# A change to a kernel

A Trainium2 kernel in raw Bass. Each change is traced through the code before it is run; then its result is given, and at the end why.

## The inputs

From the reference program:

~~~python
D_MODEL = 1024
BATCH = 1
SEQ = 256
DEPTH = 2
PLE_DIM = 256
MLA_HEADS = 8
MLA_NOPE = 64
MLA_ROPE = 32
MLA_V = 64
MLA_QK = MLA_NOPE + MLA_ROPE
MLA_Q_LORA = 384
MLA_KV_LORA = 128
ROPE_THETA = 10000.0
Q_BLOCK = 128
FNET_GROUPS = 4
GQA_Q_HEADS = 8
GQA_KV_HEADS = 2
GQA_GROUP = GQA_Q_HEADS // GQA_KV_HEADS
GQA_HEAD_DIM = 64
WINDOW = 128
WIN_BLOCK = 128
FFN_DIM = -(-8 * D_MODEL // (3 * 256)) * 256
RMS_EPS = 1e-6
IN_SPLITS = (MLA_Q_LORA, MLA_KV_LORA, MLA_ROPE,
             GQA_Q_HEADS * GQA_HEAD_DIM, GQA_KV_HEADS * GQA_HEAD_DIM, GQA_KV_HEADS * GQA_HEAD_DIM,
             D_MODEL, D_MODEL, D_MODEL)
IN_COLS = sum(IN_SPLITS)
N_HEADS = 16
HEAD_DIM = 64
ATTN_DIM = N_HEADS * HEAD_DIM
ROT_DIM = HEAD_DIM // 4
ROPE_THETA_2 = 500000.0
D_FF = 2816
FFN_RESIDUAL_WEIGHT = 0.5
N_A_LAYERS = DEPTH // 2
N_B_LAYERS = DEPTH - N_A_LAYERS
DILATION_PAIRS = ((128, 1), (512, 4), (2048, 16))
MOBA_BLOCK = 256
MOBA_TOPK = 3
MOBA_Q_CHUNK = 32
def setup_inputs(seed=0):
    out = dict(first_inputs(seed))
    for name, value in second_inputs(seed + 1).items():
        if name != "x":
            out[name + "_2"] = value
    return out
def setup_inputs(seed=0):
    import zlib
    import numpy as np
    out = dict(_drawn_inputs(seed))
    spreads = {}
    factors = {'mla_q_norm': 3.635,
     'gqa_sink': 5.743,
     'ffn1_norm_2': 8.0,
     'mix_norm_2': 8.0,
     'ffn2_norm_2': 8.0,
     'kv_norm_2': 8.0,
     'final_norm_2': 2.727}
    for name, (base, spread) in spreads.items():
        noise = np.random.default_rng([zlib.crc32(name.encode()), seed]).standard_normal(out[name].shape)
        drawn = base * np.exp(spread * noise) if base else spread * noise
        out[name] = __import__('jax').numpy.asarray(drawn.astype(out[name].dtype))
    for name, factor in factors.items():
        out[name] = (out[name] * factor).astype(out[name].dtype)
    return out
~~~

## The kernel

This version passes the check below. Parts that the changes do not touch are left out, as marked.

~~~python
import math
from contextlib import ExitStack
import numpy as np
import concourse.bass as bass
from concourse import mybir
P = 128
S = 256
T = S // P
D = 1024
DT = D // P
DEPTH = 2
PLE = 256
# ... lines 13 to 27 left out
FFN = 2816
CH = 256
NCH = FFN // CH
H2, HD2, ROT = 16, 64, 16
# ... lines 32 to 47 left out
UNITS_FFN = 3 * NCH
SPIN = "va"
def runs(*parts):
    return "".join(k * n for k, n in parts)
HALF1 = runs(("v", 6), ("a", 4), ("a", 2), ("v", 12), ("a", 4), ("v", 4), ("a", 2), ("v", 2),
# ... lines 53 to 59 stand in the diff
    0, 4, 6, 8, 10, 14, 18, 34, 36, 40, 44, 66)
TURN_FFN2 = ("v", 4 + 2 * NCH)
TURN2 = runs(TURN_FFN2, ("v", 4), ("a", 4), ("v", 4), ("a", 16), TURN_FFN2, ("v", 4),
             TURN_FFN2, ("v", 4), ("v", 4), ("a", 4), ("a", 16), TURN_FFN2)
SCORE1 = runs(("a", H1), ("v", H1))
SCORE2 = runs(("v", 2 * H2))
CLASSES = {
    "half": (HALF1, HALF2),
    "turn": (TURN1, TURN2),
    "score": (SCORE1, SCORE2),
    "gu": ("v" * (2 * NCH), "v" * (2 * NCH * 4)),
    "pair": ("v" * H1, "v" * H2),
# ... lines 72 to 74 left out
AHEAD_ONE, AHEAD_TWO = 6, 3
BASE = 1
BY_DMA = ("landed", "gain_in", "aux_in")
PER_LAYER = dict(
    landed=32 * UNITS1 // SLOTS, hi=UNITS1, lo=UNITS1,
    half_done=len(HALF1), turn_done=len(TURN1), score_done=2 * H1, gu_done=2 * NCH, pair_done=H1,
    half_hi=3 * FGROUPS, turn_hi=TURN1.count("v") - 6, pair_hi=H1,
    squared=14, inverse=14, gain_in=48, aux_in=32, silu=2 * NCH,
    h_ready=6, c_ready=2, x_ready=6, e_ready=2, merged=2,
    q_ready=1, k_ready=1, kc_ready=1, shift=2 * H1, expd=H1, probs=2 * H1, alibi=H1,
# ... lines 85 to 89 left out
PER_CHUNK = dict(landed=32, hi=3, lo=3, used=2, gu_done=2, gu_read_v=2, turn_done=2, turn_hi=2,
                 turn_read_v=2, silu=2)
def unit_ends():
# ... lines 93 to 98 left out
    def wide(units, hf):
        return [*plain(units - 1), ("half_done", hf + 2)]
    def ffn(gu, hf):
        out = [*plain(1), ("gu_done", gu + 2)]
        for c in range(1, NCH):
            out += [*plain(1), ("gu_done", gu + 2 * c + 2), *plain(1)]
        return [*out, ("half_done", hf + 2)]
# ... lines 106 to 112 left out
    for units, hf in ((4, HF_GA), (2, HF_BA), (4, HF_GC), (2, HF_BC),
                      (4, HF_OUT), (1, HF_PROJ)):
        one += wide(units, hf)
    one += ffn(0, HF_DOWN) + wide(4, HF_PG)
    assert len(one) == UNITS1
    per_layer, used = used, 0
# ... lines 119 to 126 stand in the diff
    def __init__(self):
        self.layer = None
        self.chunk = None
    def at(self, name, n):
# ... lines 131 to 142 left out
    def read(self, cls, k):
        one, two = CLASSES[cls]
        if self.layer is None and k >= 0:
            return two[k], f"{cls}_read_{two[k]}", two[: k + 1].count(two[k])
# ... lines 147 to 157 left out
def two_blocks(nc, A, out):
    ctx = ExitStack()
    with ctx:
# ... lines 161 to 170 left out
        act_hi = sb("act_hi", [P, DT, S], F32R)
        act_lo = sb("act_lo", [P, DT, S], F32R)
# ... lines 173 to 218 left out
        with block2:
            def b2(name, shape, dt=F32):
                return block2.enter_context(nc.sbuf_tensor(name, shape, dt))
            q2 = b2("q2", [P, T, D])
            k2 = b2("k2", [P, T, D])
            v2 = b2("v2", [P, T, D])
            qT2 = b2("qT2", [P, H2 // 2, S])
            kT2 = b2("kT2", [P, H2 // 2, S])
            o2_hi = b2("o2_hi", [P, DT, S], F32R)
            o2_lo = b2("o2_lo", [P, DT, S], F32R)
# ... lines 229 to 260 left out
        def _(sp):
            w = Place()
            def load(u, parts):
                sp.wait_ge(sem("lo"), w.at("lo", u - SLOTS + 1))
                assert len(parts) == 2
                for dst, src in parts:
                    sp.dma_start(dst, src).then_inc(landed[u % SLOTS], 16)
# ... lines 268 to 270 left out
            def wide(u, name, li, k0, n0=0):
                v = u_view(raw, u, 2, D)
                load(u, [(v[:, k:k + 1, :], block(name, li, k0 + k, 1, n0, D)) for k in range(2)])
            def ffn_units(u, names, li):
# ... lines 275 to 294 left out
                with sp.Fori(0, NCH - 3) as i:
# ... lines 296 to 301 left out
                gu(last, 0, (NCH - 1) * CH)
                gu(last + 1, 4, (NCH - 1) * CH)
                down(last + 2, (NCH - 2) * CH)
                down(last + 3, (NCH - 1) * CH)
            sp.dma_start(xs[:, :, :], A["x"][0, :, :].rearrange("(t p) n -> p t n", p=P)).then_inc(s_in["x"], 16)
            with sp.Fori(0, DEPTH) as li:
# ... lines 308 to 328 left out
                for u0, g0, br, name, tiles in ((U_GATE_A, 0, U_BR_A, "w_branch_a", 4),
                                                (U_GATE_C, 2, U_BR_C, "w_branch_c", 4)):
                    for j in range(4):
                        wide(u0 + j, "w_in", li, 2 * j, Z_SMALL + g0 * D)
                    for j in range(tiles // 2):
                        wide(br + j, name, li, 2 * j)
                for j in range(4):
                    wide(U_OUT + j, "w_out", li, 2 * j)
                wide(U_PROJ, "w_ple_proj", li, 0)
                ffn_units(U_FFN, ("w_ffn_gate", "w_ffn_up", "w_ffn_down"), li)
                for j in range(4):
                    wide(U_PGATE + j, "w_ple_gate", li, 2 * j)
# ... lines 341 to 346 left out
            for n in range(3):
                for j in range(4):
                    wide(u + j, "a_w_qkv_2", 0, 2 * j, n * D)
                u += 4
            for j in range(4):
                wide(u + j, "a_w_o_2", 0, 2 * j)
# ... lines 353 to 370 stand in the diff
                sp.dma_start(out[0, t * P:(t + 1) * P, :], ht[:, t, :]).then_inc(s_in["out"], 16)
            sp.wait_ge(s_in["out"], 16 * T)
        @blk.tensor
        def _(pe):
# ... lines 375 to 378 left out
            def was_read(cls, k):
                _, name, n = w.read(cls, k)
                pe.wait_ge(sem(name), w.at(name, n))
            def unit_there(u):
                pe.wait_ge(sem("lo"), w.at("lo", u + 1))
            def product(outs, hi, lo, whs, wls, start, stop):
                for o, a in zip(outs, whs):
                    nc.tensor.matmul(o, hi, a, start=start, stop=False)
                for o, a in zip(outs, wls):
                    nc.tensor.matmul(o, hi, a, start=False, stop=False)
                for o, a in zip(outs, whs):
                    last = nc.tensor.matmul(o, lo, a, start=False, stop=stop)
                return last
            def turn(k, src, n, rows=P, dst=None):
                free_before("turn", k)
# ... lines 394 to 397 left out
            def stay_warm(k, n):
                free_before("turn", k)
                for _ in range(n):
                    nc.tensor.transpose(ps[:, 2 + k % 2, 0:P], ident[:, :], ident[:, :])
            def rows(k, name, n, src=None, ahead=AHEAD_TWO):
                src = ht if src is None else src
                turned = [False, False]
                def turn_tile(t):
                    if not turned[t]:
                        turned[t] = True
                        pe.wait_ge(sem(name), w.at(name, n + t + 1))
                        for g in range(2):
                            turn(k + 2 * t + g, lambda j: src[:, t, (4 * g + j) * P:(4 * g + j + 1) * P], 4)
                def ready(t, kt):
                    if kt in (0, ahead):
                        turn_tile(0 if (t, kt) == (0, 0) else 1)
                    if kt % 4 == 0:
                        was_read("turn", k + 2 * t + kt // 4)
                return ready, turn_tile
            def wide_job(u, units, hf, hi, lo, ready=None, late=None):
                for j0 in range(0, units, 2):
                    for t in range(T):
                        for j in range(j0, min(j0 + 2, units)):
# ... lines 421 to 424 left out
                            if late and (j, t) == (units - 1, T - 1):
                                late()
                            vh, vl = u_view(whi, u + j, 2, D), u_view(wlo, u + j, 2, D)
                            for k in range(2):
# ... lines 429 to 432 left out
                                last = product(outs, hi[:, kt, t * P:(t + 1) * P], lo[:, kt, t * P:(t + 1) * P],
# ... lines 434 to 440 left out
            def ffn(u, gu, tn, hf, ready):
                def gate_up(u, gu, ready=None):
                    def tile(t):
                        free_before("gu", gu + t)
                        for j in range(2):
# ... lines 446 to 448 left out
                            for k in range(4):
# ... lines 450 to 452 left out
                                last = product([ps[:, t, :]], act_hi[:, kt, t * P:(t + 1) * P],
                                               act_lo[:, kt, t * P:(t + 1) * P],
# ... lines 455 to 459 left out
                def turn_hidden(n, tn, tiles=range(T)):
                    for t in tiles:
                        pe.wait_ge(sem("gu_read_v"), w.at("gu_read_v", n + t + 1))
                        turn(tn + t, lambda j: hid[:, t, j * P:(j + 1) * P], CH // P)
                def down(u, tn, tiles=range(T), start=False, stop=False):
                    unit_there(u)
                    vh, vl = u_view(whi, u, 2, D), u_view(wlo, u, 2, D)
                    for t in tiles:
                        if start:
                            free_before("half", hf + t)
                        was_read("turn", tn + t)
# ... lines 471 to 490 left out
                with pe.Fori(0, NCH - 3) as i:
# ... lines 492 to 494 left out
                u, gu, tn = u + UNITS_FFN - 4, gu + 2 * (NCH - 1), tn + 2 * (NCH - 1)
# ... lines 496 to 498 left out
                down(u + 2, tn - T, tiles=(0,))
                turn_hidden(gu, tn, tiles=(0,))
# ... lines 501 to 504 left out
            def head(i, sc, tn, q, k, v, causal):
# ... lines 506 to 513 left out
                def turn_probs():
                    free_before("turn", tn)
                    pe.wait_ge(sem("probs"), w.at("probs", sc + 1))
# ... lines 517 to 534 left out
            def attend(heads, scored, values):
                n = len(heads)
                for s in range(n):
                    for i in (s, s + 1) if s == 0 else (s + 1,):
                        if scored <= i < n:
                            heads[i][0]()
                    if s == 2:
                        was_read("half", values)
                    if s >= 2:
                        heads[s - 2][2]()
                    if s >= 1:
                        heads[s - 1][1]()
# ... lines 547 to 561 left out
            def layer1():
# ... lines 563 to 642 left out
                pe.wait_ge(sem("q_ready"), w.at("q_ready", 1))
# ... lines 644 to 648 left out
                for t in range(T):
                    for g in range(2):
                        turn(TN_K + 2 * t + g, lambda j: kfull[:, t, 4 * g + j, :], 4, QK)
                for k in (TN_QC + 1, TN_KC + 1, TN_Q + 3, TN_K + 3):
                    was_read("turn", k)
# ... lines 654 to 663 left out
                def half_job(i, hi, lo, tiles=range(T)):
# ... lines 665 to 667 left out
                    for t in tiles:
# ... lines 669 to 671 left out
                        for k in range(4):
                            last = product([ps[:, 4 + 2 * t, :]], hi[:, 4 * j + k, t * P:(t + 1) * P],
                                           lo[:, 4 * j + k, t * P:(t + 1) * P],
# ... lines 675 to 682 left out
                others += [lambda i=i: half_job(i, act_hi, act_lo) for i in range(4)]
                branch = [lambda i=i: half_job(i, four_hi, four_lo) for i in range(4, 7)]
                branch += [lambda t=t: half_job(7, four_hi, four_lo, (t,)) for t in range(T)]
                def first_branch():
                    was_read("half", HF_F + 3 * FGROUPS - 1)
# ... lines 688 to 690 left out
                def after_heads(t, kt):
                    if (t, kt) == (0, 1):
                        heads[-1][2]()
                    if kt == 0:
                        was_read("pair", H1 - T + t)
                wide_job(U_GATE_A, 4, HF_GA, act_hi, act_lo, after_heads)
                wide_job(U_BR_A, 2, HF_BA, co_hi, co_lo)
                wide_job(U_GATE_C, 4, HF_GC, act_hi, act_lo)
                pe.wait_ge(sem("aux_in"), w.at("aux_in", 32))
                for t in range(T):
                    turn(TN_P + t, lambda j: probT[:, 0, t, j * P:(j + 1) * P], PLE // P)
                merged, turn_merged = rows(TN_MERGE, "h_ready", 2)
                wide_job(U_BR_C, 2, HF_BC, oc_hi, oc_lo, late=lambda: turn_merged(0))
                wide_job(U_OUT, 4, HF_OUT, act_hi, act_lo, merged)
                for t in range(T):
                    was_read("turn", TN_P + t)
                wide_job(U_PROJ, 1, HF_PROJ, hid_hi, hid_lo)
                ffn(U_FFN, 0, TN_HID, HF_DOWN, rows(TN_FFN, "h_ready", 4, ahead=AHEAD_ONE)[0])
                stay_warm(TN_PLE, WARM_SHORT)
                wide_job(U_PGATE, 4, HF_PG, act_hi, act_lo, rows(TN_PLE, "x_ready", 2, xs)[0])
# ... lines 711 to 719 left out
            def h_rows(ahead=AHEAD_TWO):
                nonlocal tn, hr
                hr += 2
                tn += 4
                return rows(tn - 4, "h_ready", hr - 2, ahead=ahead)[0]
            def ffn_here():
                nonlocal u, gu, tn, hf
                ready = h_rows(AHEAD_ONE)
                ffn(u, gu, tn, hf, ready)
                u, gu, tn, hf = u + UNITS_FFN, gu + 2 * NCH, tn + 2 * NCH, hf + 2
                if tn < len(TURN2):
                    stay_warm(tn, WARM_SHORT)
            def wide_here(hi, lo, ready=None):
                nonlocal u, hf
                wide_job(u, 4, hf, hi, lo, ready)
                u, hf = u + 4, hf + 2
            def head_turner(name, n, src):
# ... lines 737 to 739 left out
                def turn_heads(e):
# ... lines 741 to 743 left out
                    turn(base + e, lambda j: src[:, t, (4 * g + j) * P:(4 * g + j + 1) * P], 4)
                return turn_heads, base + 3
            def beside(steps, ready=None):
                def call(t, kt):
                    if ready is not None:
                        ready(t, kt)
                    if (t, kt) in steps:
                        steps[t, kt]()
                return call
            def heads_here(sc):
                nonlocal tn
                heads = []
                for i in range(H2):
                    part = slice(HD2 * (i % 2), HD2 * (i % 2 + 1))
                    heads.append(head(i, sc + i, tn + i, halves2(qT2[part, i // 2, :]), kT2[part, i // 2, :],
                                      v2[:, :, i * HD2:(i + 1) * HD2], True))
                tn += H2
                return heads
            def output_job(heads, pair):
# ... lines 763 to 765 left out
                wide_here(o2_hi, o2_lo, beside({
                    (0, 0): lambda: was_read("pair", pair - 1), (0, 1): last_turn, (0, 2): heads[-1][2],
                    (1, 0): lambda: was_read("pair", pair)}))
            ffn_here()
            wide_here(act_hi, act_lo, h_rows())
            turn_q, last_q = head_turner("q_ready", 1, q2)
            wide_here(act_hi, act_lo, beside({(0, 4 + e): lambda e=e: turn_q(e) for e in range(4)}))
            turn_k, last_k = head_turner("k_ready", 1, k2)
            heads = heads_here(0)
            def first_score():
                for k in (last_q - 1, last_q, last_k - 1, last_k):
                    was_read("turn", k)
                heads[0][0]()
            steps = {(0, 4 + e): lambda e=e: turn_k(e) for e in range(4)}
            steps.update({(1, 5): first_score, (1, 6): heads[1][0]})
            wide_here(act_hi, act_lo, beside(steps))
# ... lines 782 to 801 stand in the diff
            return n % PER_LAYER["squared"] if w.layer is not None else n
        def soft_of(i):
            return [soft[:, n, i % 4, :] for n in range(5)]
        @blk.scalar
        def _(act):
            w = Place()
            done = [0]
            def split(n):
                for _ in range(n):
                    u = done[0]
                    if w.layer is None and u == len(ENDS2):
                        return
                    act.wait_ge(landed[u % SLOTS], w.at(f"landed{u % SLOTS}", 32 * (u // SLOTS + 1)))
                    if not at_start:
                        name, k = w.end_of(u - SLOTS)
                        act.wait_ge(sem(name), w.at(name, k))
                    words = unit_words(u) if w.layer is not None else UW
                    nc.scalar.activation(whi[:, u % SLOTS, 0:words], raw[:, u % SLOTS, 0:words], ACT.Copy)\
                        .then_inc(sem("hi"), 1)
                    done[0] += 1
            def turned_hi(k, dst, n=4):
                act.wait_ge(sem("turn_done"), w.at("turn_done", k + 1))
                nc.scalar.activation(dst, ps[:, 2 + k % 2, 0:n * P].rearrange("p (j c) -> p j c", j=n),
                                     ACT.Copy).then_inc(sem("turn_hi"), 1)
            def turned_copy(k, dst, n=4, rows=P):
# ... lines 827 to 836 stand in the diff
                return ps[:, 4 + 2 * (hf % 2):4 + 2 * (hf % 2) + banks, :].rearrange("p b n -> p (b n)")
            def square(n, src):
                words = src.shape[-1]
                act.wait_ge(sem("squared"), w.at("squared", n))
                nc.scalar.activation(junk[:, 0:words], src, ACT.Square, scale=float(words) ** -0.5,
                                     accum_out=stat[:, stat_of(w, n), 0:1])\
                    .then_inc(sem("squared"), 1)
            def ffn(gu, tn, silu_n):
                def silu(gu, t, tn=None):
                    act.wait_ge(sem("gu_done"), w.at("gu_done", gu + t + 1))
                    if tn is not None:
                        act.wait_ge(sem("turn_done"), w.at("turn_done", tn + t + 1))
                    nc.scalar.activation(hid[:, t, :], ps[:, t, 0:CH], ACT.Silu).then_inc(sem("silu"), 1)
                def hidden_hi(tn, tiles=range(T)):
                    for t in tiles:
                        turned_hi(tn + t, hid_hi[:, :, t * P:(t + 1) * P], CH // P)
                def chunk(gu, tn):
                    silu(gu, 0, tn)
                    hidden_hi(tn)
                    split(1)
                    silu(gu, 1, tn)
                    split(2)
                silu(gu, 0)
                split(1)
                silu(gu, 1)
                split(1)
                chunk(gu + 2, tn)
                with act.Fori(0, NCH - 3) as i:
                    w.chunk = i
                    chunk(gu + 4, tn + 2)
                w.chunk = None
                done[0] += 3 * (NCH - 4)
                last = NCH - 1
                gu, tn = gu + 2 * last, tn + 2 * last
                hidden_hi(tn - T)
                silu(gu, 0, tn - T)
                hidden_hi(tn, (0,))
                split(1)
                silu(gu, 1, tn - T)
                split(1)
                hidden_hi(tn, (1,))
                split(1)
            def exps(i, scale=None, sink_h=None, causal=False):
                _, nm, sm, _, es = soft_of(i)
                if causal:
                    _, name, k = w.read("score", i)
                    act.wait_ge(sem(name), w.at(name, k))
                else:
                    act.wait_ge(sem("shift"), w.at("shift", i + 1))
                if sink_h is not None:
                    nc.scalar.activation(es, nm, ACT.Exp, bias=sink[:, sink_h:sink_h + 1])
                for t in range(T):
                    cols = (t + 1) * P if causal else S
                    src = prob[:, i % PROBS, t, 0:cols] if scale is None else ps[:, i % 2, t * S:t * S + cols]
                    last = nc.scalar.activation(prob[:, i % PROBS, t, 0:cols], src, ACT.Exp, bias=nm[:, t:t + 1],
                                                scale=scale or (-1.0 if causal else 1.0),
                                                accum_out=sm[:, t:t + 1])
                last.then_inc(sem("expd" if scale is None else "score_read_a"), 1)
            def probs_turned(sc, tn, causal):
                act.wait_ge(sem("turn_done"), w.at("turn_done", tn + 1))
                bank = ps[:, 2 + tn % 2, :].rearrange("p (k n) -> p k n", k=T)
                if causal:
                    nc.scalar.activation(probT[:, sc % 2, 0, :], bank[:, 0, :], ACT.Copy)
                    nc.scalar.activation(probT[:, sc % 2, 1, P:S], bank[:, 1, P:S], ACT.Copy)\
                        .then_inc(sem("turn_read_a"), 1)
                else:
                    nc.scalar.activation(probT[:, sc % 2, :, :], bank, ACT.Copy).then_inc(sem("turn_read_a"), 1)
            def pair_hi(pair, dst):
                act.wait_ge(sem("pair_done"), w.at("pair_done", pair + 1))
                nc.scalar.activation(dst, ps[:, 5 + 2 * (pair % 2), 0:S], ACT.Copy).then_inc(sem("pair_hi"), 1)
            def layer1():
                turned_rows_hi(TN_MIX, (1,))
# ... lines 909 to 914 left out
                for t in range(T):
                    turned_hi(TN_C + t, co_hi[:, :, t * P:(t + 1) * P])
# ... lines 917 to 950 left out
                def head_exps(i):
                    if i < H1:
                        exps(i, scale=float(QK) ** -0.5)
                    elif i < heads:
                        exps(i, sink_h=i - H1)
# ... lines 956 to 995 left out
                for t in range(T):
                    turned_hi(TN_P + t, hid_hi[:, :, t * P:(t + 1) * P], PLE // P)
                split(1)
                turned_rows_hi(TN_MERGE, (0,))
                split(1)
                turned_rows_hi(TN_MERGE, (1,))
# ... lines 1002 to 1019 left out
                turned_rows_hi(TN_FFN, (0,))
                copy_proj(1)
                split(1)
                turned_rows_hi(TN_FFN, (1,))
                ffn(0, TN_HID, 0)
                square_half(10, HF_DOWN)
                square_half(11, HF_DOWN + 1)
                turned_rows_hi(TN_PLE, (0,))
                split(1)
                turned_rows_hi(TN_PLE, (1,))
# ... lines 1030 to 1043 left out
                turned_rows_hi(len(TURN1) + TN_MIX, (0,))
# ... lines 1045 to 1058 left out
            turned_rows_hi(TN_MIX, (0,))
# ... lines 1060 to 1067 left out
                assert done[0] == UNITS1 + SLOTS, done
            w.layer = None
            done[0] = SLOTS
            sq, tn, hf, gu, hv = T, 0, 0, 0, 0
# ... lines 1072 to 1085 stand in the diff
                        square_tile(hv - T, t)
                    sq += T
            def ffn_here():
                nonlocal tn, hf, gu, hv
                ffn(gu, tn, 0)
                tn, hf, gu, hv = tn + 2 * NCH, hf + T, gu + 2 * NCH, hv + T
            def copy_out(dst, early=None, between=None, late=False):
                nonlocal hf
                split(1)
                if early is not None:
                    early()
                split(1)
                for t in range(T):
                    if t == 1 and between is not None:
                        between()
                    half_there(hf + t)
                    nc.scalar.activation(dst[:, t, :], half_bank(hf + t, 2), ACT.Copy)\
                        .then_inc(sem("half_read_a"), 1)
                    if between is None and (t == 0 or not late):
                        split(1)
                hf += T
            def turn_queries():
                nonlocal tn
                for t in range(T):
                    for g in range(2):
                        turned_copy(tn + 2 * t + g, qT2[:, 4 * g:4 * g + 4, t * P:(t + 1) * P])
                tn += 4
            def attend(sc, first=0):
                nonlocal tn
                for s in range(first, H2 + 2):
                    if s < H2:
                        exps(sc + s, causal=True)
                    if s >= 2 and s % 2:
                        pair = (s - 2) // 2
                        pair_hi((sc // 2) + pair, o2_hi[:, pair, :])
                    if 1 <= s <= H2:
                        probs_turned(sc + s - 1, tn + s - 1, True)
                tn += H2
            turned_rows_hi(tn, (1,))
            tn += 4
            ffn_here()
            next_rows()
# ... lines 1128 to 1145 stand in the diff
            tn += 4
            ffn_here()
# ... lines 1148 to 1156 stand in the diff
            for t in range(T):
                square_tile(hv - T, t)
        @blk.vector
        def _(dve):
# ... lines 1161 to 1167 left out
            def split(n):
                for _ in range(n):
                    u = done[0]
                    if w.layer is None and u == len(ENDS2):
                        return
                    dve.wait_ge(sem("hi"), w.at("hi", u + 1))
                    words = unit_words(u) if w.layer is not None else UW
                    nc.vector.tensor_tensor(wlo[:, u % SLOTS, 0:words], raw[:, u % SLOTS, 0:words],
                                            whi[:, u % SLOTS, 0:words].bitcast(F32), ALU.subtract)\
                        .then_inc(sem("lo"), 1)
                    done[0] += 1
            def rest(dst, src, hi):
                return nc.vector.tensor_tensor(dst, src, hi.bitcast(F32), ALU.subtract)
            hi_n = [0]
            def turned_lo(k, dst, hi, n=4):
                hi_n[0] += 1
                dve.wait_ge(sem("turn_hi"), w.at("turn_hi", hi_n[0]))
                rest(dst, ps[:, 2 + k % 2, 0:n * P].rearrange("p (j c) -> p j c", j=n), hi)\
                    .then_inc(sem("turn_read_v"), 1)
            def turned_copy(k, dst, n=4, rows=P):
# ... lines 1188 to 1198 stand in the diff
                return ps[:, 4 + 2 * (hf % 2):4 + 2 * (hf % 2) + banks, :].rearrange("p b n -> p (b n)")
            def scaled(n, g, dst, src, cols=None):
                dve.wait_ge(sem("inverse"), w.at("inverse", n + 1))
                dve.wait_ge(sem(f"gain_in{g % 2}"), w.at(f"gain_in{g % 2}", 16 * (g // 2 + 1)))
                row = gains[:, g % 2, :] if cols is None else gains[:, g % 2, cols[0]:cols[1]]
                return nc.vector.scalar_tensor_tensor(dst, src, stat[:, stat_of(w, n), 1:2], row,
                                                      ALU.mult, ALU.mult)
            def ffn(gu, tn):
                def times_up(gu, t):
                    dve.wait_ge(sem("silu"), w.at("silu", gu + t + 1))
                    nc.vector.tensor_tensor(hid[:, t, :], hid[:, t, :], ps[:, t, CH:2 * CH], ALU.mult)\
                        .then_inc(sem("gu_read_v"), 1)
                def hidden_lo(tn, tiles=range(T)):
                    for t in tiles:
                        at = (slice(None), slice(None), slice(t * P, (t + 1) * P))
                        turned_lo(tn + t, hid_lo[at], hid_hi[at], CH // P)
                def chunk(gu, tn):
                    times_up(gu, 0)
                    hidden_lo(tn)
                    split(1)
                    times_up(gu, 1)
                    split(2)
                times_up(gu, 0)
                split(1)
                times_up(gu, 1)
                split(1)
                chunk(gu + 2, tn)
                with dve.Fori(0, NCH - 3) as i:
                    w.chunk = i
                    chunk(gu + 4, tn + 2)
                w.chunk = None
                done[0] += 3 * (NCH - 4)
                hi_n[0] += T * (NCH - 4)
                gu, tn = gu + 2 * (NCH - 1), tn + 2 * (NCH - 1)
                hidden_lo(tn - T)
                times_up(gu, 0)
                hidden_lo(tn, (0,))
                split(1)
                times_up(gu, 1)
                split(1)
                hidden_lo(tn, (1,))
            def shifts(i, add=None, scale=1.0, sink_h=None, causal=False):
                mx, nm, _, _, _ = soft_of(i)
                dve.wait_ge(sem("score_done"), w.at("score_done", i + 1))
                if add is None:
                    link(nc.vector.tensor_reduce(mx, ps[:, i % 2, :].rearrange("p (t n) -> p t n", t=T),
                                                 AX.X, ALU.max))
                    nc.vector.tensor_scalar(nm, mx, -scale, None, ALU.mult).then_inc(sem("shift"), 1)
# ... lines 1247 to 1250 left out
                if sink_h is None:
                    for t in range(T):
                        cols = (t + 1) * P if causal else S
                        last = nc.vector.tensor_tensor_reduce(
                            out=prob[:, i % PROBS, t, 0:cols], in0=ps[:, i % 2, t * S:t * S + cols],
                            in1=add[:, t, 0:cols], scale=-scale, scalar=3e38, op0=ALU.add, op1=ALU.min,
# ... lines 1257 to 1259 left out
                for t in range(T):
                    cols = (t + 1) * P if causal else S
                    last = nc.vector.tensor_tensor_reduce(
                        out=prob[:, i % PROBS, t, 0:cols], in0=ps[:, i % 2, t * S:t * S + cols],
                        in1=add[:, t, 0:cols], scale=scale, scalar=-3e38, op0=ALU.add, op1=ALU.max,
# ... lines 1265 to 1270 left out
            def normalise(i, ready, with_sink=False, causal=False):
# ... lines 1272 to 1276 left out
                for t in range(T):
                    cols = (t + 1) * P if causal else S
# ... lines 1279 to 1281 left out
            def pair_lo(pair, dst, hi):
                dve.wait_ge(sem("pair_hi"), w.at("pair_hi", pair + 1))
                rest(dst, ps[:, 5 + 2 * (pair % 2), 0:S], hi).then_inc(sem("pair_read_v"), 1)
# ... lines 1285 to 1293 left out
            def layer1():
                nonlocal half_hi
                half_hi = 0
                turned_rows_lo(TN_MIX, 1)
# ... lines 1298 to 1316 left out
                for t in range(T):
                    at = (slice(None), slice(None), slice(t * P, (t + 1) * P))
                    turned_lo(TN_C + t, co_lo[at], co_hi[at])
# ... lines 1320 to 1353 left out
                def other(x):
# ... lines 1355 to 1366 left out
                    if x == 0:
                        done[0] += 2
                        dve.wait_ge(sem("lo"), w.at("lo", done[0]))
                    if x != 7:
                        split(1)
                def times_gate(dst, t, n0, n1, gate_hf, src):
                    _, name, k = w.read("half", gate_hf)
                    dve.wait_ge(sem(name), w.at(name, k))
                    nc.vector.tensor_tensor(dst[:, t, n0:n1], gate[:, t, n0:n1], src, ALU.mult)\
# ... lines 1376 to 1378 left out
                for s in range(heads + 1):
                    head_shifts(s + 1)
                    if s >= 1 and s % 2 == 0:
                        pair = (s - 1) // 2
                        k = pair % (H1 // 2)
                        hi, lo = (co_hi, co_lo) if pair < H1 // 2 else (oc_hi, oc_lo)
                        pair_lo(pair, lo[:, k, :], hi[:, k, :])
# ... lines 1386 to 1400 left out
                for t in range(T):
                    at = (slice(None), slice(None), slice(t * P, (t + 1) * P))
                    turned_lo(TN_P + t, hid_lo[at], hid_hi[at], PLE // P)
                add_branch(0, HF_GC, HF_BC, "h_ready")
                turned_rows_lo(TN_MERGE, 0)
                split(1)
                add_branch(1, HF_GC + 1, HF_BC + 1, "h_ready")
                turned_rows_lo(TN_MERGE, 1)
# ... lines 1409 to 1413 left out
                turned_rows_lo(TN_FFN, 0)
# ... lines 1415 to 1417 left out
                turned_rows_lo(TN_FFN, 1)
                ffn(0, TN_HID)
                residual(10, 4, HF_DOWN, 0)
                turned_rows_lo(TN_PLE, 0)
# ... lines 1422 to 1424 left out
                turned_rows_lo(TN_PLE, 1)
# ... lines 1426 to 1440 left out
                turned_rows_lo(len(TURN1) + TN_MIX, 0)
# ... lines 1442 to 1453 left out
            turned_rows_lo(TN_MIX, 0)
# ... lines 1455 to 1460 left out
            for src, dst in ((posk[:, :], ki), (posq[:, :], posi)):
                parts(nc.vector.tensor_scalar(dst[:, 0, :], src, 12, None, ALU.arith_shift_right))
                parts(nc.vector.tensor_scalar(dst[:, 1, :], src, 4095, None, ALU.bitwise_and))
# ... lines 1464 to 1490 left out
            def add_tile(t, scale):
                half_there(hf + t)
                if scale is None:
                    nc.vector.tensor_tensor(xs[:, t, :], xs[:, t, :], half_bank(hf + t, 2), ALU.add)\
                        .then_inc(sem("half_read_v"), 1)
# ... lines 1496 to 1511 stand in the diff
                ffn(gu, tn)
                tn, gu = tn + 2 * NCH, gu + 2 * NCH
            def turn_keys():
# ... lines 1515 to 1519 left out
            def attend(sc, mask_n, early=0):
                nonlocal tn
                dve.wait_ge(s_in["mask"], 16 * mask_n)
                for i in range(H2):
                    head_turns[sc + i] = tn + i
                for s in range(H2 + 3):
                    if s < H2:
                        shifts(sc + s, add=mask, scale=float(HD2) ** -0.5, causal=True)
                    if s >= 4 and s % 2 == 0:
                        pair = (s - 3) // 2
                        pair_lo(sc // 2 + pair, o2_lo[:, pair, :], o2_hi[:, pair, :])
                    if s == 0:
                        split(early)
                    if 1 <= s <= H2:
                        normalise(sc + s - 1, ("expd", sc + s), causal=True)
                tn += H2
            turned_rows_lo(tn, 1)
            tn += 4
            ffn_here()
            add_and_norm(0.5)
            split(9)
            hf += 3 * T
            tn += 4
            turn_keys()
            split(1)
            attend(0, 1, early=1)
# ... lines 1546 to 1557 stand in the diff
            n, tn = n + T, tn + 4
            ffn_here()
# ... lines 1560 to 1570 stand in the diff
                add_tile(t, 0.5)
                scaled(n + t, n // 2, ht[:, t, :], xs[:, t, :]).then_inc(sem("result"), 1)
        @blk.gpsimd
        def _(pool):
# ... lines 1575 to 1591 left out
            def rotate(src, dst, c, s, n_heads, half, ready):
                tiles = src[0].shape[1]
                words = tiles * n_heads * half
                flat = alibi[:, :, :, :].rearrange("p a t n -> p (a t n)")
                prod = [flat[:, k * words:(k + 1) * words].rearrange("p (t h c) -> p t h c", t=tiles, h=n_heads)
                        for k in range(4)]
                shape = [P, tiles, n_heads, half]
# ... lines 1599 to 1604 left out
                if dst[0].shape[2] != n_heads:
                    a, b, c_, d = (q.to_broadcast(list(dst[0].shape)) for q in prod)
                for t in range(tiles):
                    nc.gpsimd.tensor_tensor(dst[0][:, t], a[:, t], b[:, t], ALU.subtract)
                    last = nc.gpsimd.tensor_tensor(dst[1][:, t], c_[:, t], d[:, t], ALU.add)
                last.then_inc(sem(ready), 1)
            def layer1(li):
# ... lines 1612 to 1628 left out
                rotate(halves, halves, cs1[:, 0], cs1[:, 1], H1, r, "q_ready")
                pool.wait_ge(sem("q_ready"), w.at("q_ready", 1))
# ... lines 1631 to 1634 left out
                for i in range(H1):
# ... lines 1636 to 1640 left out
                    if i == 1:
                        for u in (U_GATE_B, U_GATE_B + 1):
                            pool.wait_ge(sem("lo"), w.at("lo", u))
                            pool.wait_ge(sem("hi"), w.at("hi", u + 1))
                            nc.gpsimd.tensor_tensor(wlo[:, u % SLOTS, :], raw[:, u % SLOTS, :],
                                                    whi[:, u % SLOTS, :].bitcast(F32), ALU.subtract)\
                                .then_inc(sem("lo"), 1)
# ... lines 1648 to 1733 left out
            def norm_here():
                nonlocal n
                for t in range(T):
                    inverse(n + t)
                n += T
                if n // 2 + 1 < 8:
                    load_gain(first_row + n // 2 + 1, (n // 2 + 1) % 2, ("h_ready", n))
            def rotate_heads(buf, ready, after, n_ready):
                v = buf[:, :, :].rearrange("p t (h c) -> p t h c", h=H2)
                for t in range(T):
                    one = slice(t, t + 1)
                    pool.wait_ge(sem("half_read_a"), w.at("half_read_a", after - T + t + 1))
                    halves = (v[:, one, :, 0:ROT // 2], v[:, one, :, ROT // 2:ROT])
                    rotate(halves, halves, cs2[:, 0, one], cs2[:, 1, one], H2, ROT // 2, ready)
                    pool.wait_ge(sem(ready), w.at(ready, T * (n_ready - 1) + t + 1))
# ... lines 1749 to 1754 left out
            load_gain(first_row + 2, 0, ("h_ready", 2))
            norm_here()
            rotate_heads(q2, "q_ready", 2, 1)
            rotate_heads(k2, "k_ready", 4, 1)
# ... lines 1759 to 1768 stand in the diff
    i = np.arange(S)
    angle = 2 * np.pi * (np.outer(i, i) % S) / S
    c, s = np.cos(angle) / 16.0, np.sin(angle) / 16.0
    dft = np.concatenate([c, -s, s], axis=1).astype(np.float32)
# ... lines 1773 to 1787 left out
_WEIGHTS = ("w_in", "w_uq", "w_ukv", "w_branch_a", "w_branch_b", "w_branch_c", "w_out", "w_ffn_gate",
            "w_ffn_up", "w_ffn_down", "w_ple_proj", "w_ple_gate", "ffn1_w_gate_2", "ffn1_w_up_2",
            "ffn1_w_down_2", "ffn2_w_gate_2", "ffn2_w_up_2", "ffn2_w_down_2", "a_w_qkv_2", "a_w_o_2",
            "kv_w_2", "b_w_q_2", "b_w_o_2")
def device_arrays(inputs):
# ... lines 1793 to 1806 left out
    arrays.update(host_constants())
# ... lines 1808 to 1819 left out
~~~

## The check

Each version is built for the chip and then run in the instruction-level simulator with its race detector on. The run must end, and the outputs must be finite and agree with the reference within bounds. A version can fail by a data race, a semaphore race, a deadlock, NaN or inf, wrong values, a read of memory that it has not written, or a refusal by the build. The simulator fills memory that was never written with NaN and refuses most reads of bytes that still belong to an earlier tile. The race detector takes semaphore waits and drains, with what follows from them, as order. Queue order serves between TensorE's matmuls and transposes, except in the row-tile case below; on another engine it does not order a compute instruction's write after an earlier compute instruction's read, whatever the distance. It also counts as data races, when nothing orders them, two engines on one PSUM bank and 32-partition quadrant, reads included; two matmuls from different row tiles of one tiling mode into one bank and quadrant; and two Pool instructions in which different Q7 cores both read or both write the same 16 partitions, the cores being counted from each operand's start partition. A wait on an engine's compute instruction covers its earlier compute instructions. Most reads of SBUF or PSUM bytes last written under another tensor's name are refused, padding included.

## Change 1, to the kernel above

~~~diff
--- before.py
+++ after.py
@@ -53,7 +53,7 @@
              ("a", 2), ("v", 2), ("v", 2), ("a", 2), ("v", 2), ("a", 2))
 HF_Z, HF_UQ, HF_UKV, HF_F, HF_GB, HF_BB, HF_GA, HF_BA, HF_GC, HF_BC, HF_OUT, HF_PROJ, HF_DOWN, HF_PG = (
     0, 6, 10, 12, 24, 28, 32, 34, 36, 38, 40, 42, 44, 46)
-HALF2 = runs(("v", 2), ("a", 6), ("v", 2), ("v", 2), ("a", 4), ("v", 2), ("a", 2), ("v", 2), ("v", 2))
+HALF2 = runs(("v", 2), ("a", 6), ("v", 2), ("v", 2), ("a", 2), ("v", 2), ("a", 4), ("v", 2), ("v", 2))
 TURN1 = runs(("v", 4), ("v", 2), ("a", 2), ("v", 2), ("a", 4), ("v", 4), ("a", 16), ("v", 2),
              ("v", 4), ("v", 4), ("v", 2 * NCH), ("v", 4))
 TN_MIX, TN_C, TN_QC, TN_KC, TN_Q, TN_K, TN_HEAD, TN_P, TN_MERGE, TN_FFN, TN_HID, TN_PLE = (
@@ -119,8 +119,8 @@
     two = ffn(0, 0)
     for n in range(4):
         two += wide(4, 2 + 2 * n)
-    two += ffn(2 * NCH, 10) + wide(4, 12) + wide(4, 14) + ffn(4 * NCH, 16)
-    two += wide(4, 18) + wide(4, 20) + ffn(6 * NCH, 22)
+    two += ffn(2 * NCH, 10) + wide(4, 12) + ffn(4 * NCH, 14)
+    two += wide(4, 16) + wide(4, 18) + wide(4, 20) + ffn(6 * NCH, 22)
     return one, two, per_layer
 ENDS1, ENDS2, PER_LAYER["used"] = unit_ends()
 class Place:
@@ -353,18 +353,21 @@
             u += 4
             ffn_units(u, ffn2, 0)
             u += UNITS_FFN
-            for n in range(2):
+            def shared(u, n):
                 for j in range(4):
                     v = u_view(raw, u + j, 2, D)
                     load(u + j, [(v[:, k, :], A["kv_w_2"][(2 * j + k) * P:(2 * j + k + 1) * P, n * D:(n + 1) * D])
                                  for k in range(2)])
-                u += 4
+            shared(u, 0)
+            u += 4
             ffn_units(u, ffn1, 1)
             u += UNITS_FFN
-            for name in ("b_w_q_2", "b_w_o_2"):
-                for j in range(4):
-                    wide(u + j, name, 0, 2 * j)
-                u += 4
+            for j in range(4):
+                wide(u + j, "b_w_q_2", 0, 2 * j)
+            shared(u + 4, 1)
+            for j in range(4):
+                wide(u + 8 + j, "b_w_o_2", 0, 2 * j)
+            u += 12
             ffn_units(u, ffn2, 1)
             for t in range(T):
                 sp.wait_ge(sem("result"), t + 1)
@@ -782,20 +785,17 @@
             attend(heads, 2, hf - 1)
             output_job(heads, H2 // 2 - 1)
             ffn_here()
-            wide_here(act_hi, act_lo, h_rows())
-            wide_here(act_hi, act_lo)
-            values_read = hf - 1
+            wide_here(o2_hi, o2_lo, h_rows())
             ffn_here()
             ready = h_rows()
             turn_k, last_k = head_turner("k_ready", 2, k2)
             wide_here(act_hi, act_lo, beside({(1, 4 + e): lambda e=e: turn_k(e) for e in range(4)}, ready))
             turn_q, last_q = head_turner("q_ready", 2, q2)
-            for e in range(4):
-                turn_q(e)
             heads = heads_here(H2)
-            for k in (last_k - 1, last_k, last_q - 1, last_q):
-                was_read("turn", k)
-            attend(heads, 0, values_read)
+            steps = {(0, 4 + e): lambda e=e: turn_q(e) for e in range(4)}
+            steps.update({(1, 5): first_score, (1, 6): heads[1][0]})
+            wide_here(o2_hi, o2_lo, beside(steps))
+            attend(heads, 2, hf - 1)
             output_job(heads, H2 - 1)
             ffn_here()
         def stat_of(w, n):
@@ -827,10 +827,10 @@
                 act.wait_ge(sem("turn_done"), w.at("turn_done", k + 1))
                 nc.scalar.activation(dst, ps[0:rows, 2 + k % 2, 0:n * P].rearrange("p (j c) -> p j c", j=n),
                                      ACT.Copy).then_inc(sem("turn_read_a"), 1)
-            def turned_rows_hi(k, tiles=range(T)):
+            def turned_rows_hi(k, tiles=range(T), dst=act_hi):
                 for t in tiles:
                     for g in range(2):
-                        turned_hi(k + 2 * t + g, act_hi[:, 4 * g:4 * g + 4, t * P:(t + 1) * P])
+                        turned_hi(k + 2 * t + g, dst[:, 4 * g:4 * g + 4, t * P:(t + 1) * P])
             def half_there(hf):
                 act.wait_ge(sem("half_done"), w.at("half_done", hf + 1))
             def half_bank(hf, banks=1):
@@ -1072,14 +1072,14 @@
             def square_tile(ready, t):
                 act.wait_ge(sem("half_read_v"), w.at("half_read_v", ready + t + 1))
                 square(sq + t, xs[:, t, :])
-            def next_rows(early=0, again=False):
+            def next_rows(early=0, again=False, dst=act_hi):
                 nonlocal sq, tn
                 square_tile(hv - T, 0)
                 split(early)
-                turned_rows_hi(tn, (0,))
+                turned_rows_hi(tn, (0,), dst)
                 square_tile(hv - T, 1)
                 split(1)
-                turned_rows_hi(tn, (1,))
+                turned_rows_hi(tn, (1,), dst)
                 sq, tn = sq + T, tn + 4
                 if again:
                     for t in range(T):
@@ -1128,18 +1128,17 @@
             copy_out(q2)
             copy_out(k2, early=turn_queries)
             tn += 4
-            def first_head():
-                exps(0, causal=True)
-                split(1)
-            copy_out(v2, between=first_head)
+            def first_head(sc):
+                exps(sc, causal=True)
+                split(1)
+            copy_out(v2, between=lambda: first_head(0))
             attend(0, 1)
             split(3)
             hf, hv = hf + T, hv + T
             next_rows(early=1)
             ffn_here()
-            next_rows(again=True)
-            copy_out(k2)
-            copy_out(v2, late=True)
+            next_rows(again=True, dst=o2_hi)
+            copy_out(k2, late=True)
             turned_rows_hi(tn, (0,))
             split(1)
             turned_rows_hi(tn, (1,))
@@ -1148,9 +1147,9 @@
             next_rows()
             tn += 4
             copy_out(q2)
-            turn_queries()
-            attend(H2)
-            split(2)
+            copy_out(v2, early=turn_queries, between=lambda: first_head(H2))
+            attend(H2, 1)
+            split(3)
             hf, hv = hf + T, hv + T
             next_rows(early=1)
             ffn_here()
@@ -1188,11 +1187,11 @@
                 dve.wait_ge(sem("turn_done"), w.at("turn_done", k + 1))
                 nc.vector.tensor_copy(dst, ps[0:rows, 2 + k % 2, 0:n * P].rearrange("p (j c) -> p j c", j=n))\
                     .then_inc(sem("turn_read_v"), 1)
-            def turned_rows_lo(k, t=None):
+            def turned_rows_lo(k, t=None, lo=act_lo, hi=act_hi):
                 for tt in range(T) if t is None else (t,):
                     for g in range(2):
                         at = (slice(None), slice(4 * g, 4 * g + 4), slice(tt * P, (tt + 1) * P))
-                        turned_lo(k + 2 * tt + g, act_lo[at], act_hi[at])
+                        turned_lo(k + 2 * tt + g, lo[at], hi[at])
             def half_there(hf):
                 dve.wait_ge(sem("half_done"), w.at("half_done", hf + 1))
             def half_bank(hf, banks=1):
@@ -1496,16 +1495,16 @@
                 else:
                     nc.vector.scalar_tensor_tensor(xs[:, t, :], half_bank(hf + t, 2), scale, xs[:, t, :],
                                                    ALU.mult, ALU.add).then_inc(sem("half_read_v"), 1)
-            def add_and_norm(scale=None):
+            def add_and_norm(scale=None, lo=act_lo, hi=act_hi):
                 nonlocal n, tn, hf
                 add_tile(0, scale)
                 norm_tile(0)
                 add_tile(1, scale)
-                turned_rows_lo(tn, 0)
+                turned_rows_lo(tn, 0, lo, hi)
                 split(1)
                 norm_tile(1)
                 split(1)
-                turned_rows_lo(tn, 1)
+                turned_rows_lo(tn, 1, lo, hi)
                 n, tn, hf = n + T, tn + 4, hf + T
             def ffn_here():
                 nonlocal tn, gu
@@ -1546,12 +1545,11 @@
             split(3)
             add_and_norm()
             ffn_here()
-            add_and_norm(0.5)
-            split(4)
+            add_and_norm(0.5, o2_lo, o2_hi)
             for t in range(T):
                 norm_tile(t)
             split(3)
-            hf += 2 * T
+            hf += T
             turned_rows_lo(tn, 0)
             split(1)
             turned_rows_lo(tn, 1)
@@ -1560,11 +1558,11 @@
             add_and_norm(0.5)
             split(2)
             turn_keys()
-            split(2)
-            hf += T
+            split(4)
+            hf += 2 * T
             tn += 4
-            attend(H2, 2)
-            split(2)
+            attend(H2, 2, early=1)
+            split(3)
             add_and_norm()
             ffn_here()
             for t in range(T):
@@ -1759,10 +1757,10 @@
             norm_here()
             load_mask(1)
             norm_here()
+            norm_here()
             rotate_heads(k2, "k_ready", 8, 2)
             norm_here()
-            norm_here()
-            rotate_heads(q2, "q_ready", 12, 2)
+            rotate_heads(q2, "q_ready", 10, 2)
             norm_here()
             norm_here()
 def host_constants():
~~~

### Trace

1. The diff, hunk by hunk.
   - HALF2: the a4/v2/a2 run becomes a2/v2/a4, which sets the readers of half jobs 12 to 19.
   - `unit_ends`: order is now k, ffn, q, v, out, ffn.
   - SP: `shared(u, 0)`, ffn, q, `shared(u + 4, 1)`, w_o.
   - TensorE: k job reads `o2_hi/o2_lo`; v job moves after q and also reads o2; query turns and the first scores (banks 2/3 and 0/1) sit inside the v job.
   - ScalarE: `dst` parameter, `copy_out` order, `first_head(sc)`, split counts.
   - VectorE: `lo`/`hi` parameters, split counts, `hf` steps.
   - Pool: one `norm_here` moves before the k2 rotation; q rotation waits at 10 rather than 12.

2. Half numbering. HALF2 is now v 0-1, a 2-7, v 8-11, a 12-13, v 14-15, a 16-19, v 20-23. TensorE runs ffn 0, q 2, k 4, v 6, out 8, ffn 10, k 12, ffn 14, q 16, v 18, out 20, ffn 22. ENDS2 names 10, 12, 14, 16, 18, 20, 22. ScalarE: after ffn 12, `copy_out(k2)` takes 12-13, ffn makes it 16, q2 takes 16-17 and v2 takes 18-19. VectorE: 10 to 12, `hf += T` gives 14, then 16, `hf += 2 * T` gives 20. All three agree.

3. Unit order. With NCH = 11 each ffn is 33 units. Units: k 82-85, ffn 86-118, q 119-122, v 123-126, out 127-130, ffn 131-163, total 164. SP loads in that order, with v columns from `n*D:(n+1)*D` at n = 1. `wide_here` and `ffn_here` consume in that order.

4. Do the split counts still line up with the ffn loops? `landed=32` per chunk, with three units per chunk, implies three slots. Counting splits past the prefill, ScalarE: ffn gives 32 and next_rows 1, so 33; q and k 8, so 41; v 3, so 44; 3, so 47; 2, so 49; ffn 81; rows 82. Then `copy_out(k2, late=True)` gives 2 + 1, so 85, and the split between row tiles gives 86, exactly the first ffn unit. ffn 118, rows 119, q 123, v 126, split(3) 129, early rows 131, the last ffn's start.
   VectorE: 31 + 2 = 33, 9 gives 42, 43, 44, 47, 49, 80, 82; `split(3)` 85, 86; ffn 117, 119; `split(2)` 121; `split(4)` 125; early 126; 129; 131. Every ffn starts at the same relative offset on both engines, so loop waits keep their pattern. The tail is cut off by `u == len(ENDS2)`.

5. Is o2 free when the kv rows are written? ScalarE `turned_hi` waits `turn_done` for turns that TensorE issues after the first output job's matmuls, and those are the last TensorE readers. The VectorE reads of old o2_hi in `pair_lo` are covered by `was_read("pair", ...)` before that job ends. VectorE writes o2_lo only after `turn_hi`. o2_hi and o2_lo are F32R `[P, DT, S]`; the write view and matmul slices match act's.

6. Is o2 complete before the k and v jobs read it? `h_rows()` calls `was_read("turn", ...)` for each of four turns; the increment sits on VectorE's subtraction, which follows ScalarE's write. The v job passes no row `ready`, but TensorE has already made those waits, and the ffn between writes act_hi/act_lo and hid, not o2.

7. Can attention overwrite o2 while the v job reads it? `pair_hi(..., o2_hi[:, pair, :])` waits `pair_done`; value products are `heads[s - 2][2]()` inside `attend`, issued after `wide_here(o2_hi, o2_lo, beside(steps))`. The Trainium skill (tensor engine) states that matmuls start and complete in program order, so a pair increment follows all v-job reads. `pair_lo` is behind `pair_hi`. Closed.

8. `first_score` was built for the first attention. It reads `last_q`, `last_k` and `heads` by closure when called, after all three are rebound. `heads[1][0]` in `steps.update` is taken after `heads = heads_here(H2)`. It waits the last two turns of each set, one per bank, and the readers' counts cover the earlier ones. Turn numbering: rows v4, keys v4, queries a4, probs a16; TensorE allocates k first, then q. ScalarE skips keys with `tn += 4`, then takes queries. It matches TURN2.

9. Deadlock around the q and v jobs. In the q job, `turn_k` runs at t = 1, kt 4-7, on units 121 and 122. VectorE's `split(2)` before `turn_keys` needs ScalarE to free 119 and 120, both finished in the job's first half. In the v job, queries turn at t = 0, kt 4-7, units 125 and 126. Unit 126 needs unit 123's slot, freed by `copy_out(v2)`'s first split before `early()`. VectorE meets it within `split(4)`, whose last needs 124 freed after the query copies; those depend on turns that no longer need VectorE. Then `shifts(16)` waits the score at (1, 5). ScalarE copies half 18, runs `exps(16)` after that shift, and frees 125, whose last use is at (1, 5). VectorE's `early=1` meets this. No cycle.

10. Deadlock around the k job: ScalarE frees 82, 83, copies half 12, frees 84, copies 13. Units 86 and 87 need 83 and 84 freed, so the ffn can begin. Its row turns need `h_ready` 9 and 10. VectorE's `norm_tile` follows `turned_rows_lo(tn, 1, ...)`, behind all four kv-row turns, so ht is not overwritten under TensorE.

11. Pool. The moved `norm_here` is n = 8, 9. The squares come from `again`, before `copy_out(k2)`. Its gain load waits `h_ready` 10, which needs those inverses and rows, and not `copy_out(k2)`. Then `rotate_heads(k2, ..., 8, 2)` waits half_read_a 7, 8: six from the first attention plus two for k. The next norm (n = 10, 11) precedes the q rotation, as its rows feed the q job.

12. Are the banks clear? Scores in 0/1 follow the ffn; `turn_hidden` waited for each `gu_read_v`, which also follows silu. Pair banks 5/7 follow half jobs 18 and 19; `attend(heads, 2, hf - 1)` waits the read of 19, and ScalarE's increment at 19 covers its earlier copy of 18. The bodies of `free_before` and `head` are left out, but their indices are unchanged in kind. v2's old readers are value products long before `half_done` 19.

13. Weighing. Half, turn, unit, gain and rotation counts all agree, and no cycle was found. The riskiest access is the v job's late read of o2 against `pair_hi`; it closes because `pair_hi` waits `pair_done`, raised after the v job on TensorE. The values are still the kv-normed rows times the second half of `kv_w_2`. The forecast is a pass, with residual risk in the omitted helper bodies.

Verdict before the run: it passes the check (chance of passing: 90 in 100).

### Result

The version passed the check. It also gave the right result on a Trainium2 chip.

## Why change 1 passed

A near version deadlocked:

~~~text
DeadlockException: Deadlock detected!
simulate(): machine quiescent with 47 timeline(s) still parked — deadlock:
  core 0 I-10650: parked on SemWait { wait: SyncWait { sync_type: semaphore, id: 128, ant_name: Some("half_read_a"), wait_mode: sem_ge_imm, wait_value: Some(44), wait_reg: None }, receive_overhead_ns: 35 }
  core 0 I-5068: parked on SemWait { wait: SyncWait { sync_type: semaphore, id: 101, ant_name: Some("lo"), wait_mode: sem_ge_imm, wait_value: Some(231), wait_reg: None }, receive_overhead_ns: 29 }
[cut]
~~~

From that version to this one:

~~~diff
--- before.py
+++ after.py
@@ -1758,6 +1758,6 @@
             load_mask(1)
             norm_here()
+            norm_here()
             rotate_heads(k2, "k_ready", 8, 2)
-            norm_here()
             norm_here()
             rotate_heads(q2, "q_ready", 10, 2)
~~~

The riskiest place is the Pool order around the k rotation.

VectorE now runs `add_and_norm(0.5, o2_lo, o2_hi)`, then `norm_tile(t)`, and only then `split(3)`, whose first unit is 85, the k job's last. `scaled` waits for `inverse`, which Pool's `norm_here` raises. In this version that `norm_here` stands before `rotate_heads(k2, "k_ready", 8, 2)`, so VectorE goes on, TensorE gets unit 85, and ScalarE copies halves 12 and 13 for the rotation.

The near version rotates first. Pool waits for the k copy, the copy for `half_done`, TensorE for unit 85's `lo`, VectorE for `inverse`, and Pool has not reached it: a cycle. The message fits. HALF1 has 18 "a" reads per layer, 36 in two. Both k halves need unit 85, so Pool must stop at the first rotation tile, which waits for 7 more, 43; the printed `BASE = 1` likely supplies the last one, 44, though the body of `at` is left out. It does not name engines, so the pair is likely. The `lo` wait of 231 would be unit 85's (86 in the second block, plus 1) if UNITS1 were 72, but UNITS1 is not printed.

The kernel before the change also rotated first, but `split(4)` stood before the norm tiles and supplied unit 85. The rule comes from the code: engine streams run in order, and a stream must not wait on work that needs its own later increment.

The trace in hindsight. The forecast was right. Step 11 decides it: it puts the moved `norm_here` ahead of the k rotation and ties its squares to `again`, "before `copy_out(k2)`". Step 10 gives the unit order but considers `norm_tile` only for overwriting ht; neither step says that unit 85's split sits behind `inverse`, so why the Pool order matters is never stated. Steps 4 to 6 and 9 to 12 lean partly on left-out bodies: `norm_tile`, Pool's `inverse`, `free_before`, `head` and the prefill of VectorE's `done`. The pass, in the simulator and on the chip, settles the doubt left over the helper bodies for this version.

To carry over. When weight splits are moved behind a norm that waits on another engine, check that this engine reaches the norm's increment before it waits on any product that needs those splits.
